# A change to a kernel

A Trainium2 kernel in raw Bass. Each change is traced through the code before it is run; then its result is given, and at the end why.

## The inputs

From the reference program:

~~~python
D_MODEL = 1024
BATCH = 1
SEQ = 256
DEPTH = 2
F32 = jnp.float32
EPS = 1e-6
MEM_LEN = 256
MAX_POS_OFFSET = 1024
SSM_WIDTH = 512
SSM_GROUP = 16
SSM_GROUPS = SSM_WIDTH // SSM_GROUP
SSM_STATE = 64
DT_MIN = 1e-3
DT_MAX = 1e-1
ATT_HEAD_DIM = 64
ATT_SLOTS = 4
DIL_PAIRS = ((128, 1), (512, 4), (2048, 16))
N_DIL = len(DIL_PAIRS)
ATT_HEADS = ATT_SLOTS * N_DIL
ATT_WIDTH = ATT_HEADS * ATT_HEAD_DIM
ATT_OUT = ATT_SLOTS * ATT_HEAD_DIM
BLOCK = 128
ROPE_THETA = 10000.0
X_HEADS = 4
X_HEAD_DIM = 128
X_WIDTH = X_HEADS * X_HEAD_DIM
N_BRANCH = 3
IN_COLS = SSM_WIDTH + 3 * ATT_WIDTH + X_WIDTH + N_BRANCH * D_MODEL
D_FF = 2816
N_EXPERTS = 8
TOP_K = 2
D_FF_EXPERT = 3584
N_DENSE = (DEPTH + 1) // 2
N_MOE = DEPTH // 2
kernel_name = 'hybrid_s5_dilated_memory_moe_block'
~~~

The reference program's inputs, by name, type and shape:

~~~text
x: float32 [1, 256, 1024]
mem: float32 [1, 256, 1024]
positions: int32 [1, 256]
norm_mix: float32 [2, 1024]
w_in: float32 [2, 1024, 6400]
ssm_a_re: float32 [2, 32, 64]
ssm_a_im: float32 [2, 32, 64]
ssm_log_dt: float32 [2, 32]
ssm_b_re: float32 [2, 32, 64, 16]
ssm_b_im: float32 [2, 32, 64, 16]
ssm_c_re: float32 [2, 32, 16, 64]
ssm_c_im: float32 [2, 32, 16, 64]
ssm_d: float32 [2, 512]
ssm_w_glu: float32 [2, 512, 1024]
w_ssm_out: float32 [2, 512, 1024]
att_q_norm: float32 [2, 64]
att_k_norm: float32 [2, 64]
w_att_out: float32 [2, 256, 1024]
norm_mem: float32 [2, 1024]
w_mem_kv: float32 [2, 1024, 1024]
mem_q_norm: float32 [2, 128]
mem_k_norm: float32 [2, 128]
w_mem_out: float32 [2, 512, 1024]
w_o: float32 [2, 1024, 1024]
norm_ffn: float32 [2, 1024]
ffn_w_gate: float32 [1, 1024, 2816]
ffn_w_up: float32 [1, 1024, 2816]
ffn_w_down: float32 [1, 2816, 1024]
moe_w_router: float32 [1, 1024, 8]
moe_w_gate: float32 [1, 8, 1024, 3584]
moe_w_up: float32 [1, 8, 1024, 3584]
moe_w_down: float32 [1, 8, 3584, 1024]
~~~

## The kernel

This version passes the check below. Parts that the changes do not touch are left out, as marked.

~~~python
import math
from contextlib import ExitStack
import numpy as np
import concourse.bass as bass
from concourse import mybir
F32 = mybir.dt.float32
F32R = mybir.dt.float32r
I32 = mybir.dt.int32
ALU = mybir.AluOpType
ACT = mybir.ActivationFunctionType
AX = mybir.AxisListType
P = 128
# ... lines 13 to 21 left out
def decoder_trunk(nc, x_in, mem_in, positions, norm_mix, w_in, a_re, a_im, log_dt, b_re, b_im,
# ... lines 23 to 27 left out
    L = norm_mix.shape[0]
# ... lines 29 to 31 left out
    GROUPS, STATE = a_re.shape[1:]
    GCH = b_re.shape[3]
    SSM = GROUPS * GCH
    KS = SSM // P
    NJ = GROUPS * STATE // P
    HALF = SEQ // 2
    NV = NJ // 4
# ... lines 39 to 44 left out
    AW = HEADS * HD
    XD = g_mq.shape[1]
    XW = w_mem_kv.shape[2] // 2
    XH = XW // XD
    Q0, K0, V0, MQ0, GATE0 = SSM, SSM + AW, SSM + 2 * AW, SSM + 3 * AW, SSM + 3 * AW + XW
# ... lines 50 to 52 left out
    assert SEQ == MEM == 2 * P and 2 * STATE == P and L == 2 and HD == 64 and XD == P
# ... lines 54 to 64 left out
    assert COLS == IN_FULL * BANK + 256 and FF % 256 == 0 and FE % BANK == 0 and NF % 2 == 1
    assert FFN_TILES % H == 0 and MOE_TILES % RM == 0
    ctx = ExitStack()
    sems = {}
    def sem(name):
        if name not in sems:
            sems[name] = ctx.enter_context(nc.semaphore(name))
        return sems[name]
    def buffers(stack):
        return lambda name, shape, dt=F32: stack.enter_context(nc.sbuf_tensor(name, shape, dt))
    with ctx:
# ... lines 76 to 100 left out
        before = sb("before", [P, P])
# ... lines 102 to 111 left out
        half_neg = sb("half_neg", [P, 64])
# ... lines 113 to 137 left out
        bT = mb("bT", [P, NJ // 4, 2, P])
        gT_lo = renamed("gT_lo", [P, KS, SEQ], F32R)
        cT = mb("cT", [P, NJ, 2, 2 * GCH])
# ... lines 141 to 143 left out
        spT = mb("spT", [P, 12, NJ])
        dt16 = mb("dt16", [NJ, 2])
# ... lines 146 to 150 left out
        stat = mb("stat", [P, 8, 4])
        early = ExitStack()
        eb = buffers(early)
        bT2 = eb("bT2", [P, NJ // 4, 2, P])
        cT2 = eb("cT2", [P, NJ, 2, 2 * GCH])
        mT = eb("mT", [P, NJ // 4, P])
# ... lines 157 to 160 left out
        costab = eb("costab", [P, NJ, HALF])
        ahead = ExitStack()
        ab = buffers(ahead)
        sp16_next = ab("sp16_next", [NJ, 12, P])
        b_raw_next = ab("b_raw_next", [P, 2, NJ, GCH])
        b_bar_next = ab("b_bar_next", [P, 2, NJ, 2 * GCH])
        b_tmp_next = ab("b_tmp_next", [P, NJ, GCH])
        b_tmp2_next = ab("b_tmp2_next", [P, NJ, GCH])
        c_raw_next = ab("c_raw_next", [P, 2, 4, P])
        ahead.close()
        sintab = eb("sintab", [P, NJ, HALF])
# ... lines 172 to 256 left out
        TABLE_PIECES = ((0, 4), (4, NJ))
# ... lines 258 to 273 left out
        b_raws = (z[:, 1, GATE0:GATE0 + 2 * NJ * GCH].rearrange("p (r j c) -> p r j c", r=2, j=NJ), b_raw_next[:])
        b_bars = (z[:, 1, GATE0 + 512:GATE0 + 512 + 2 * NJ * 2 * GCH].rearrange(
            "p (r j c) -> p r j c", r=2, j=NJ), b_bar_next[:])
        b_tmps = (z[:, 0, GATE0 + 1024:GATE0 + 1024 + NJ * GCH].rearrange("p (j c) -> p j c", j=NJ), b_tmp_next[:])
        b_tmps2 = (z[:, 0, GATE0 + 1280:GATE0 + 1280 + NJ * GCH].rearrange("p (j c) -> p j c", j=NJ), b_tmp2_next[:])
        b2_bars = (z[:, 1, GATE0 + 1536:GATE0 + 2560].rearrange("p (r j c) -> p r j c", r=2, j=NJ),
                   flat(hT)[:, 0:1024].rearrange("p (r j c) -> p r j c", r=2, j=NJ))
        b2_tmps = tuple([w[:, i * 256:(i + 1) * 256].rearrange("p (j c) -> p j c", j=NJ) for i in range(2)]
                        for w in (z[:, 1, GATE0 + 2560:COLS], flat(hT)[:, 1024:1536]))
        c2_tmps = tuple(w.rearrange("p (j r c) -> p j r c", j=NJ, r=2) for w in (flat(gT), flat(hT)[:, 1024:2048]))
        sp16s = (z[0:NJ, 0, GATE0 + 1536:GATE0 + 1536 + 12 * P].rearrange("j (i s) -> j i s", i=12), sp16_next[:])
        c_raws = (z[:, 0, GATE0:GATE0 + 2 * 4 * P].rearrange("p (r q s) -> p r q s", r=2, q=4), c_raw_next[:])
        def blocks(w, k0, k1, n0, n1):
            return w[k0 * P:k1 * P, n0:n1].rearrange("(k p) n -> p k n", p=P)
        def mix_tiles(l):
# ... lines 289 to 301 left out
            assert len(t) == MIX_TILES
# ... lines 303 to 306 left out
        def tile_uses():
# ... lines 308 to 318 left out
            assert col == COL_TILES and len(uses) == MIX_TILES
            return uses, mid
        USES, MIDDLE = tile_uses()
        assert NG == 3 and 2 * SLOTS * HD == BANK
# ... lines 323 to 333 left out
        wa, wb, wp, wc, *wv = [z[:, i // 3, GATE0 + i % 3 * 4 * SEQ:GATE0 + (i % 3 + 1) * 4 * SEQ]
                           .rearrange("p (s r t) -> p s r t", s=4, r=2) for i in range(6)]
        assert Q0 + AW <= 3 * BANK and Q0 + 2 * AW <= 4 * BANK and MQ0 + XW <= 7 * BANK
# ... lines 337 to 347 left out
        assert MIX_TILES == KV_TILES + OUT_TILE + 9
        assert (SSM_COLS + 1) * BANK >= GATE0 and len(FILL) == UNITS + 2
# ... lines 350 to 361 left out
        lrates = [sem(f"layer_rates_loaded{l}") for l in range(L)]
# ... lines 363 to 368 left out
        def load_rates(queue, l):
            rates = lrates[l]
            queue.dma_start(sp16s[l][:, 0, :], a_re[l].rearrange("(j g) p -> j (g p)", g=2)).then_inc(rates, 16)
            queue.dma_start(sp16s[l][:, 1, :], a_im[l].rearrange("(j g) p -> j (g p)", g=2)).then_inc(rates, 16)
# ... lines 373 to 479 left out
        def _(pool):
            built = sem("pool_chain")
            n = [0]
            def chain(ins):
                n[0] += 1
                ins.then_inc(built, 1)
                pool.wait_ge(built, n[0])
# ... lines 487 to 497 left out
            def second_input(l):
# ... lines 499 to 506 left out
                nc.gpsimd.tensor_tensor(g_re, p, q, ALU.subtract)
                chain(nc.gpsimd.memset(b2_bars[l], 0.0))
                nc.gpsimd.tensor_tensor(p, l_re, f_im, ALU.mult)
                chain(nc.gpsimd.tensor_tensor(q, l_im, f_re, ALU.mult))
                chain(nc.gpsimd.tensor_tensor(g_im, p, q, ALU.add))
                pool.wait_ge(lparams[l], 16 * 6)
                b_raw, (u, w) = b_raws[l], b2_tmps[l]
                g_re, g_im = spread(g_re, 2, GCH), spread(g_im, 2, GCH)
                for r, (p, q, op) in enumerate(((g_re, g_im, ALU.subtract), (g_im, g_re, ALU.add))):
                    nc.gpsimd.tensor_tensor(u, b_raw[:, 0], p, ALU.mult)
                    chain(nc.gpsimd.tensor_tensor(w, b_raw[:, 1], q, ALU.mult))
                    for g in range(2):
                        rows = slice(g * STATE, (g + 1) * STATE)
                        last = nc.gpsimd.tensor_tensor(b2_bars[l][rows, r, :, g * GCH:(g + 1) * GCH], u[rows], w[rows], op)
                    if r == 0:
                        chain(last)
                last.then_inc(sem("b2_bar_ready"), 1)
                pool.wait_ge(sem("b2_bar_ready"), l + 1)
                nc.gpsimd.memset(mT[:], 0.0).then_inc(sem("mT_zero"), 1)
            def second_output(l):
                if l == 0:
                    pool.wait_ge(sem("transposed_used"), batches_to(0, "c"))
                else:
                    pool.wait_ge(sem("next_batch_used"), 3)
                t = c2_tmps[l]
                if l == 0:
                    pool.wait_ge(sem("second_products_ready"), 1)
                else:
                    by_re, by_im = (spread(spread(spT[:, i, :], 2, 2), 3, 2 * GCH) for i in (6, 7))
                    nc.gpsimd.tensor_tensor(cT2[:], cT[:], by_re, ALU.mult)
                    chain(nc.gpsimd.tensor_tensor(t, cT[:], by_im, ALU.mult))
                nc.gpsimd.tensor_tensor(cT2[:, :, 0, :], cT2[:, :, 0, :], t[:, :, 1, :], ALU.add)
                nc.gpsimd.tensor_tensor(cT2[:, :, 1, :], cT2[:, :, 1, :], t[:, :, 0, :], ALU.subtract).then_inc(
                    sem("second_output_ready"), 1)
            nc.gpsimd.memset(half_neg[:], -0.5)
            nc.gpsimd.memset(half_pi[:], math.pi / 2)
            nc.gpsimd.memset(ones[:], 1.0)
            chain(nc.gpsimd.memset(ident[:], 0.0))
            nc.gpsimd.affine_select(out=ident[:], in_=ident[:], compare_op=ALU.not_equal, fill=1.0, base=0,
                                    pattern=[[-1, P]], channel_multiplier=1).then_inc(sem("ident_ready"), 1)
            nc.gpsimd.affine_select(out=before[:], in_=ones[:], compare_op=ALU.is_gt, fill=0.0, base=0,
                                    pattern=[[1, P]], channel_multiplier=-1)
            nc.gpsimd.iota(ramp_i[:], pattern=[[1, SEQ]], base=0, channel_multiplier=0)
            for i in range(HD // 2):
                nc.gpsimd.memset(invf[:, i:i + 1], float(np.float32(10000.0) ** np.float32(-i / (HD // 2))))
            for c in range(C):
                last = nc.gpsimd.iota(dist_i[:, c, :], pattern=[[-1, SEQ]], base=SEQ + c * P, channel_multiplier=1)
            last.then_inc(sem("consts_ready"), 1)
            for c in range(C):
                chain(nc.gpsimd.memset(gmask(c, 0), 0.0))
                chain(nc.gpsimd.affine_select(out=gmask(c, 0), in_=gmask(c, 0), compare_op=ALU.is_ge, fill=NEG,
                                              base=SPAN - c * P, pattern=[[1, (c + 1) * P]], channel_multiplier=-1))
            pool.wait_ge(sem("grid_ready"), 1)
            for c in range(C):
                for g in range(NG):
                    last = nc.gpsimd.affine_select(out=gmask(c, g), in_=gmask(c, g), compare_op=ALU.is_ge, fill=NEG,
                                                   base=c * P, pattern=[[-1, (c + 1) * P]], channel_multiplier=1)
            last.then_inc(sem("mask_ready"), 1)
            ssm_zeros(0)
            pool.wait_ge(sem("x_loaded"), 16)
            load_matrices(nc.gpsimd, 0)
            for l in range(L):
                for qk, g in enumerate((g_q, g_k)):
                    pool.dma_start(gqk[:, l, qk, :], g[l:l + 1, :].to_broadcast([P, HD])).then_inc(params, 16)
            def rsqrt_mean(dst, src, count, of, done, eps=EPS):
                pool.wait_ge(*of)
# ... lines 573 to 578 stand in the diff
                rsqrt_mean(rs[:, 2:2 + C], ss[:, 2:2 + C], D, (sem("x_squared"), 2 * l + 1), sem("x_rs"))
                if l == 0:
                    pool.wait_ge(sem("phase_ready"), 2)
                    second_output(0)
                for v in range(NV):
                    if l == 0 and v == 1:
                        pool.wait_ge(sem("rope_ready"), 1)
                        pool.wait_ge(params, 16 * 2 * L)
                        rotary_gains(0)
                    if v == 2:
                        rsqrt_mean(rm2[:, 1].rearrange("p c h -> p (c h)"), rm[:, 1].rearrange("p c h -> p (c h)"), XD,
                                   (sem("mk_squared"), l + 1), sem("mk_rs"))
                    if v == 3 and l == 0:
                        pool.wait_ge(sem("qk_squared"), 1)
                        chain(nc.gpsimd.tensor_scalar(flat(rqk), flat(rqk), 1.0 / HD, EPS, ALU.mult, ALU.add))
                        for heads, done in ((slice(0, HEADS), "q_rs"), (slice(HEADS, 2 * HEADS), "qk_rs")):
                            nc.gpsimd.tensor_tensor(rqk2[:, :, heads], rqk[:, :, heads],
                                                    half_neg[:, 0:C * HEADS].rearrange("p (c h) -> p c h", c=C),
                                                    ALU.pow).then_inc(sem(done), 1)
                    elif v == 3:
                        rsqrt_mean(flat(rqk2), flat(rqk), HD, (sem("qk_squared"), l + 1), sem("qk_rs"))
                    if v == NV - 1:
                        continue
                    w = wv[v % 2]
                    pool.wait_ge(sem("states_turned"), NV * l + v + 1)
                    nc.gpsimd.tensor_tensor(w[:, :, 0, :], wc[:, :, 0, :], wp[:, :, 1, :], ALU.subtract)
                    nc.gpsimd.tensor_tensor(w[:, :, 1, :], wc[:, :, 1, :], wp[:, :, 0, :], ALU.add).then_inc(
                        sem("states_ready"), 1)
                rsqrt_mean(flat(scale_mq), rm[:, 0].rearrange("p c h -> p (c h)"), 1, (sem("mq_squared"), l + 1),
                           sem("mq_rs"), XD * EPS)
                if l == L - 1:
                    pool.wait_ge(sem("x_squared"), 2 * L)
                    chain(nc.gpsimd.tensor_tensor(ss[:, 2:2 + C], ss[:, 2:2 + C], ss[:, 0:C], ALU.add))
                rsqrt_mean(rs[:, 2:2 + C], ss[:, 2:2 + C], D, (sem("x_squared"), 2 * l + 2), sem("x_rs"))
                if l == 0:
                    load_matrices(nc.gpsimd, 1)
                    ssm_zeros(1)
                    second_input(1)
                    second_output(1)
                    rotary_gains(1)
            def expert_rows():
                pool.wait_ge(sem("memT_scaled"), 1)
                pool.dma_start(gain_row[:], norm_ffn[1:2, :].to_broadcast([P, D])).then_inc(sem("gain_row_loaded"), 16)
                pool.wait_ge(sem("h_ready"), C)
                pool.wait_ge(sem("h_hi_ready"), C)
                chain(nc.gpsimd.iota(token_i[:], pattern=[[P, C]], base=0, channel_multiplier=1))
                chain(nc.gpsimd.tensor_copy(token[:], token_i[:]))
                nc.gpsimd.tensor_scalar(spare_row[:], token[:, 0:1], float(SEQ), None, ALU.add)
                nc.gpsimd.tensor_copy(routes[:, :, :, 0], spread(token[:], 2, NE))
                nc.gpsimd.tensor_copy(routes[:, :, :, 1], ones[:, 0:C * NE].rearrange("p (c e) -> p c e", c=C)).then_inc(
                    sem("route_rows_ready"), 1)
                pool.dma_start(by_rows(sums[0:SEQ]), x[:]).then_inc(sem("sums_set"), 16)
                pool.dma_start(sums[SEQ:SEQ + P], x[:, 0, :]).then_inc(sem("sums_set"), 16)
                def slots(pair):
                    pool.wait_ge(sem("slot_values_taken"), pair + 1)
                    v = slot_values[:, pair % 2]
                    chain(nc.gpsimd.tensor_scalar(row_of[:], v[:, :, 1], -1.0, 1.0, ALU.mult, ALU.add))
                    chain(nc.gpsimd.tensor_tensor(row_of[:], row_of[:], spare_row[:].to_broadcast([P, 2]), ALU.mult))
                    chain(nc.gpsimd.tensor_tensor(row_of[:], row_of[:], v[:, :, 0], ALU.add))
                    if pair > 1:
                        pool.wait_ge(sem("rows_added"), 16 * 2 * (pair - 1))
                    chain(nc.gpsimd.tensor_copy(row_i[:, pair % 2], row_of[:]))
                    nc.gpsimd.tensor_tensor(slot_gate[:, pair % 2], v[:, :, 2], v[:, :, 3], ALU.add).then_inc(
# ... lines 642 to 649 left out
                for e in range(NE - 1):
# ... lines 651 to 661 left out
                    pool.indirect_dma_start(sums, row_index(e), y_rows[:], None, compute_op=ALU.add).then_inc(
# ... lines 663 to 667 left out
        def _(pe):
# ... lines 669 to 738 left out
            def mixer(l):
# ... lines 740 to 752 left out
                def coefficients():
                    batch([sp16s[0][:, i, :] for i in COEFFICIENTS], (sem("ssm_params"), 1))
# ... lines 755 to 788 left out
                def direct_matrix():
# ... lines 790 to 792 left out
                    for j in range(NJ):
# ... lines 794 to 1009 left out
            def dense():
# ... lines 1011 to 1066 left out
                for f in range(2, NF - 1):
                    if f in (3, 5):
                        next_batch([c_raws[1][:, (f - 3) // 2, q, :] for q in range(4)], (lparams[1], 16 * 6))
                    if f == 4:
                        next_batch([sp16s[1][:, i, :] for i in COEFFICIENTS], (sem("ssm_params"), 2))
# ... lines 1072 to 1080 left out
            def experts():
# ... lines 1082 to 1108 left out
                def gather(pair, half, bank=6):
                    pe.wait_ge(sem("dispatch_ready"), pair + 1)
                    pe.wait_ge(sem("h_ready"), C)
                    for k in range(half * KT, (half + 1) * KT):
                        o = ps[:, bank + k % KT // 2, k % 2 * 2 * P:(k % 2 + 1) * 2 * P]
                        for i, part_ in enumerate((h_hi, h_lo)):
                            for c in range(C):
                                last = nc.tensor.matmul(o, part_[:, c, k * P:(k + 1) * P],
# ... lines 1117 to 1235 left out
                def first_gather():
                    pe.wait_ge(sem("dispatch_ready"), 1)
                    pe.wait_ge(sem("h_hi_ready"), C)
                    for half in range(2):
                        for i, part_ in enumerate((h_hi, h_lo)):
                            for c in range(C):
                                if i == 1 and half == 0:
                                    pe.wait_ge(sem("h_ready"), c + 1)
                                for k in range(half * KT, (half + 1) * KT):
                                    o = ps[:, 6 - 2 * half + k % KT // 2, k % 2 * 2 * P:(k % 2 + 1) * 2 * P]
                                    last = nc.tensor.matmul(o, part_[:, c, k * P:(k + 1) * P],
# ... lines 1247 to 1278 left out
        def _(act):
# ... lines 1280 to 1326 left out
            def state_steps(l):
                s = sp16s[l]
                act.wait_ge(sem("angle_ready"), l + 1)
                nc.scalar.activation(s[:, 6, :], s[:, 2, :], ACT.Exp)
                nc.scalar.activation(s[:, 5, :], s[:, 9, :], ACT.Sin, scale=-1.0, bias=half_pi[0:NJ, :])
                nc.scalar.activation(s[:, 8, :], s[:, 4, :], ACT.Sin).then_inc(sem("step_ready"), 1)
            def coefficients_moves(b):
                n = len(COEFFICIENTS)
                return [(spT[:, 0:n, :], b[:, 0:n * NJ].rearrange("p (i j) -> p i j", i=n), 1.0)]
# ... lines 1336 to 1348 left out
            def mixer(l):
                if l > 0:
                    act.wait_ge(sem("x_ready"), l)
                if l == 0:
# ... lines 1353 to 1370 left out
                    act.wait_ge(lrates[l], 16 * 3)
# ... lines 1372 to 1440 left out
                if l == 0:
# ... lines 1442 to 1446 left out
                    for dst, i in ((cT2, 6), (c2_tmps[0], 7)):
                        if i == 7:
                            weights_high(l)
                        for j in range(NJ):
# ... lines 1451 to 1545 left out
                for s in range(UNITS + 2):
# ... lines 1547 to 1551 left out
                    if s < ATT_UNITS:
                        w = NG * (s // SLOTS + 1) * P
                        act.wait_ge(sem("max_ready"), UNITS * l + s + 1)
                        nc.scalar.activation(pr[:, s % 2, 0:w], sc[:, s % 2, 0:w], ACT.Exp, scale=-1.0,
                                             bias=stat[:, s, 0:1], accum_out=stat[:, s, 1:2]).then_inc(
# ... lines 1557 to 1595 left out
                def branch_gate(b, done):
                    o = slice(GATE0 + b * D, GATE0 + (b + 1) * D)
# ... lines 1598 to 1631 left out
            def dense():
# ... lines 1633 to 1674 left out
                act.wait_ge(lrates[1], 16 * 3)
# ... lines 1676 to 1842 left out
        def _(dve):
# ... lines 1844 to 1846 left out
            def chain(ins):
                n[0] += 1
                ins.then_inc(done, 1)
                dve.wait_ge(done, n[0])
            def reduce_angle(r, k, a):
                chain(V.tensor_scalar(k, a, 1 / TWO_PI, ROUND, ALU.mult, ALU.add))
                chain(V.tensor_scalar(k, k, ROUND, None, ALU.subtract))
                chain(V.scalar_tensor_tensor(out=r, in0=k, scalar=-PI_A, in1=a, op0=ALU.mult, op1=ALU.add))
                chain(V.scalar_tensor_tensor(out=r, in0=k, scalar=-PI_B, in1=r, op0=ALU.mult, op1=ALU.add))
                chain(V.scalar_tensor_tensor(out=r, in0=k, scalar=-PI_C, in1=r, op0=ALU.mult, op1=ALU.add))
# ... lines 1857 to 1859 left out
            def weights_low(l, count=1):
                for _ in range(count):
                    m = split_tiles[0]
                    split_tiles[0] += 1
                    n = BASE[l] + m - l * MIX_TILES
                    for half, o in enumerate(TILE_HALVES):
                        dve.wait_ge(sem("mixer_hi_ready"), 2 * m + half + 1)
                        V.tensor_tensor(ring_lo[:, n % R, o], ring[:, n % R, o], hi_m[:, m % 2, o].bitcast(F32),
                                        ALU.subtract).then_inc(sem("mixer_lo_ready"), 1)
            def input_low(l):
# ... lines 1870 to 1872 left out
                for q in range(0, KD, 2):
                    dve.wait_ge(sem("input_hi_ready"), KD // 2 * l + q // 2 + 1)
                    b = ps[:, 4 + (first_batch + q // 2) % 4, :]
                    for i in range(2):
                        last = V.scalar_tensor_tensor(out=xT_lo[:, q + i, :], in0=b[:, i * SEQ:(i + 1) * SEQ],
                                                      scalar=gains[:, 0, l, q + i:q + i + 1],
                                                      in1=in_hi[:, q + i, :].bitcast(F32), op0=ALU.mult, op1=ALU.subtract)
                    last.then_inc(sem("transposed_used"), 1)
            operands = [0]
            def operand_low(dst, k0, k1, batch):
                for q in range(k0, k1, 2):
                    operands[0] += 1
                    dve.wait_ge(sem("xT_hi_ready"), operands[0])
                    b = ps[:, 4 + (batch + q // 2) % 4, :]
                    V.tensor_tensor(dst[1][:, q:q + 2, :], b.rearrange("p (k t) -> p k t", k=2),
                                    dst[0][:, q:q + 2, :].bitcast(F32), ALU.subtract).then_inc(
                                        sem("transposed_used"), 1)
            def memory_low(l, q):
                for k in (q, q + 1):
                    last = V.scalar_tensor_tensor(out=mem_lo[:, k, :], in0=memT[:, k, :], scalar=gains[:, 1, l, k:k + 1],
                                                  in1=xT_hi[:, k, :].bitcast(F32), op0=ALU.mult, op1=ALU.subtract)
                return last
            def scale_rows(dst, src, r0):
                for c in range(C):
                    last = V.tensor_scalar(dst[:, c, :], src[:, c, :], rs[:, r0 + c:r0 + c + 1], None, ALU.mult)
                return last
            def setup():
                dve.wait_ge(sem("par_ready"), 1)
                for q in range(0, KD, 2):
                    dve.wait_ge(sem("memT_hi_ready"), q // 2 + 1)
                    b = ps[:, 4 + q // 2 % 4, :]
                    for i in range(2):
                        last = V.scalar_tensor_tensor(out=mem_lo[:, q + i, :], in0=b[:, i * SEQ:(i + 1) * SEQ],
                                                      scalar=gains[:, 1, 0, q + i:q + i + 1],
                                                      in1=xT_hi[:, q + i, :].bitcast(F32), op0=ALU.mult,
                                                      op1=ALU.subtract)
                    last.then_inc(sem("memT_low"), 1)
                    if q + 2 in (KT, KD):
                        weights_low(0)
            def constants():
                dve.wait_ge(sem("consts_ready"), 1)
                V.tensor_copy(ramp[:], ramp_i[:])
                for c in range(C):
                    for i, g in enumerate((1, 2)):
                        chain(V.tensor_scalar(grid_i[:, i, :], dist_i[:, c, :], DIL[g] - 1, None, ALU.bitwise_and))
                        last = V.tensor_scalar(gmask(c, g), grid_i[:, i, 0:(c + 1) * P], 0, NEG, ALU.is_gt, ALU.mult)
                last.then_inc(sem("grid_ready"), 1)
            def rotary_angles():
                dve.wait_ge(sem("pos_loaded"), 16)
                chain(V.tensor_copy(pos[:], pos_i[:]))
                for c in range(C):
                    last = V.tensor_scalar(turns[:, c, :], invf[:], pos[:, c:c + 1], None, ALU.mult)
                chain(last)
                chain(V.tensor_copy(ang[:], turns[:]))
                reduce_angle(ang[:], turns[:], ang[:]).then_inc(sem("rope_angle_ready"), 1)
            def state_rates(l):
                s = sp16s[l]
                dve.wait_ge(lrates[l], 16 * 3)
                dve.wait_ge(sem("dt_ready"), l + 1)
                dt = spread(dt16[:], 2, STATE)
                for i in range(2):
                    last = V.tensor_tensor(s[:, 2 + i, :].rearrange("j (g p) -> j g p", g=2),
                                           s[:, i, :].rearrange("j (g p) -> j g p", g=2), dt, ALU.mult)
                chain(last)
                reduce_angle(s[:, 4, :], s[:, 9, :], s[:, 3, :]).then_inc(sem("angle_ready"), 1)
# ... lines 1938 to 1944 stand in the diff
                chain(V.tensor_tensor(s[:, 5, :], s[:, 5, :], s[:, 6, :], ALU.mult))
                chain(V.tensor_scalar(s[:, 4, :], s[:, 5, :], 1.0, None, ALU.subtract))
                V.tensor_tensor(s[:, 2, :], s[:, 4, :], s[:, 0, :], ALU.mult)
                V.tensor_tensor(s[:, 9, :], s[:, 8, :], s[:, 1, :], ALU.mult)
                V.tensor_tensor(s[:, 3, :], s[:, 8, :], s[:, 0, :], ALU.mult)
                chain(V.tensor_tensor(s[:, 7, :], s[:, 4, :], s[:, 1, :], ALU.mult))
                V.tensor_tensor(s[:, 2, :], s[:, 2, :], s[:, 9, :], ALU.add)
                chain(V.tensor_tensor(s[:, 3, :], s[:, 3, :], s[:, 7, :], ALU.subtract))
                V.tensor_tensor(s[:, 7, :], s[:, 6, :], s[:, 6, :], ALU.mult)
                V.tensor_tensor(s[:, 0, :], s[:, 0, :], s[:, 0, :], ALU.mult)
                chain(V.tensor_tensor(s[:, 1, :], s[:, 1, :], s[:, 1, :], ALU.mult))
                chain(V.tensor_tensor(s[:, 0, :], s[:, 0, :], s[:, 1, :], ALU.add))
                chain(V.reciprocal(s[:, 0, :], s[:, 0, :]))
                V.tensor_tensor(s[:, 2, :], s[:, 2, :], s[:, 0, :], ALU.mult)
                V.tensor_tensor(s[:, 3, :], s[:, 3, :], s[:, 0, :], ALU.mult).then_inc(sem("ssm_params"), 1)
            def state_matrices(l):
                if l == 0:
                    dve.wait_ge(sem("transposed_used"), batches_to(l, "ssm"))
                else:
                    dve.wait_ge(sem("next_batch_used"), 2)
                dve.wait_ge(lparams[l], 16 * 6)
                dve.wait_ge(sem("zeros_ready"), l + 1)
                f_re, f_im = spread(spT[:, 4, :], 2, GCH), spread(spT[:, 5, :], 2, GCH)
                b_raw, b_bar, b_tmp, b_tmp2 = b_raws[l], b_bars[l], b_tmps[l], b_tmps2[l]
                for r, (p, q, op) in enumerate(((f_re, f_im, ALU.subtract), (f_im, f_re, ALU.add))):
                    V.tensor_tensor(b_tmp, b_raw[:, 0], p, ALU.mult)
                    chain(V.tensor_tensor(b_tmp2, b_raw[:, 1], q, ALU.mult))
                    for g in range(2):
                        rows = slice(g * STATE, (g + 1) * STATE)
                        last = V.tensor_tensor(b_bar[rows, r, :, g * GCH:(g + 1) * GCH], b_tmp[rows], b_tmp2[rows], op)
                    chain(last)
                last = V.memset(stat[:, 0, 3:4], 0.0)
                last.then_inc(sem("b_bar_ready"), 1)
            def even(t):
                return t.rearrange("p (k m) -> p m k", m=2)[:, 0, :]
            def table_turns():
                for j in range(NJ):
                    last = V.tensor_scalar(costab[:, j, :], even(ramp[:]), spT[:, 2, j:j + 1], ROUND, ALU.mult, ALU.add)
                chain(last)
                chain(V.tensor_scalar(flat(costab), flat(costab), ROUND, None, ALU.subtract))
            def table_coarse(l, between=None):
                dve.wait_ge(sem("b2_bar_ready"), l + 1)
                for j in range(NJ):
                    if j == NJ // 2 and between is not None:
                        between()
                    last = V.scalar_tensor_tensor(out=sintab[:, j, :], in0=even(ramp[:]), scalar=spT[:, 3, j:j + 1],
                                                  in1=costab[:, j, :], op0=ALU.mult, op1=ALU.subtract)
                V.tensor_tensor(spT[:, 0, :], spT[:, 2, :], spT[:, 3, :], ALU.subtract)
                chain(last)
                chain(V.memset(stat[:, 0, 3:4], 0.0))
            def table_fine(between=None):
                for j in range(NJ):
                    if j == NJ // 2 and between is not None:
                        between()
                    last = V.scalar_tensor_tensor(out=sintab[:, j, :], in0=even(ramp[:]), scalar=spT[:, 0, j:j + 1],
                                                  in1=sintab[:, j, :], op0=ALU.mult, op1=ALU.add)
                chain(last)
            def table_folds(between=None):
                for j0, j1 in TABLE_PIECES:
                    if j0 > 0 and between is not None:
                        between()
                    s_ = table(sintab, j0, j1)
                    chain(V.tensor_scalar(s_, s_, 0.4999999, -0.4999999, ALU.min, ALU.max))
                    V.scalar_tensor_tensor(out=table(costab, j0, j1), in0=s_, scalar=-1.0, in1=s_,
                                           op0=ALU.mult, op1=ALU.max).then_inc(sem("phase_ready"), 1)
            def ssm_setup(l):
                if l > 0:
                    dve.wait_ge(sem("x_ready"), l)
                    weights_low(l)
                    input_low(l)
# ... lines 2015 to 2023 stand in the diff
                weights_low(l)
                table_turns()
                weights_low(l)
                rotary_angles()
                table_coarse(l, lambda: weights_low(l))
                table_fine(lambda: weights_low(l))
                table_folds(lambda: weights_low(l))
            def ssm(l):
                if l > 0:
                    weights_low(l)
                for v in range(NV):
                    if v < 2:
                        dve.wait_ge(sem("rotation_ready"), 2 * l + v + 1)
                    cos, sin = costab[:, 4 * v:4 * v + 4, :], sintab[:, 4 * v:4 * v + 4, :]
                    bu = ps[:, 4:8, SEQ:2 * SEQ].rearrange("p s (r t) -> p s r t", r=2)
                    dve.wait_ge(sem("bu_done"), NV * l + v + 1)
                    V.tensor_tensor(wa[:], bu, spread(cos, 2, 2), ALU.mult)
                    last = V.tensor_tensor(wb[:], bu, spread(sin, 2, 2), ALU.mult)
                    last.then_inc(sem("bu_used"), 1)
                    weights_low(l)
                    dve.wait_ge(sem("bu_used"), NV * l + v + 1)
                    w = wv[v % 2]
                    if v >= 2:
                        dve.wait_ge(sem("y_done"), NV * l + v - 1)
                    V.tensor_tensor(w[:, :, 0, :], wa[:, :, 0, :], wb[:, :, 1, :], ALU.add)
                    chain(V.tensor_tensor(w[:, :, 1, :], wa[:, :, 1, :], wb[:, :, 0, :], ALU.subtract))
                    if v > 0:
                        dve.wait_ge(sem("states_ready"), NV * l + v)
                    if l == 0 and v > 0:
                        skip_path(l, v - 1)
                    for s, j in enumerate(visit_groups(v)):
                        for r in range(2):
                            last = V.tensor_tensor_scan(wp[:, s, r, :], spT[:, 1, j:j + 1].to_broadcast([P, HALF]),
                                                        w[:, s, r, :], 0.0, ALU.mult, ALU.add)
                    n[0] += 1
                    last.then_inc(done, 1)
                    weights_low(l)
                    if l > 0 and v > 0:
                        skip_path(l, v - 1)
                    dve.wait_ge(done, n[0])
                    V.tensor_tensor(wc[:], wp[:], spread(cos, 2, 2), ALU.mult)
                    V.tensor_tensor(wp[:], wp[:], spread(sin, 2, 2), ALU.mult).then_inc(sem("states_turned"), 1)
                dve.wait_ge(sem("states_turned"), NV * (l + 1))
                V.tensor_tensor(w[:, :, 0, :], wc[:, :, 0, :], wp[:, :, 1, :], ALU.subtract)
                V.tensor_tensor(w[:, :, 1, :], wc[:, :, 1, :], wp[:, :, 0, :], ALU.add).then_inc(sem("states_ready"), 1)
                if l > 0:
                    weights_low(l)
            def skip_path(l, q):
                dve.wait_ge(sem("y_done"), NV * l + q + 1)
                if q == 0:
                    dve.wait_ge(params, 16 * 2 * L)
                V.scalar_tensor_tensor(out=gT[:, q, :], in0=uT[:, q, :], scalar=dsk[:, l, q:q + 1],
                                       in1=ps[:, 6 + q % 2, 0:SEQ], op0=ALU.mult,
                                       op1=ALU.add).then_inc(sem("y_used"), 1)
            def attention_inputs(l):
                dve.wait_ge(sem("rgain_ready"), l + 1)
                dve.wait_ge(sem("states_turned"), NV * (l + 1))
                a, b = turned[:, 0], turned[:, 1]
                a_, b_ = (t.rearrange("p c (h d) -> p c h d", d=HD) for t in (a, b))
                lo_, hi_ = slice(0, HD // 2), slice(HD // 2, HD)
                def rotate(i, rows=range(C)):
                    dve.wait_ge(sem("columns_used"), COL_TILES * l + 2 + (3, 4)[i])
# ... lines 2086 to 2097 left out
                    V.tensor_tensor(by_head[:, some, :, lo_], a_[:, some, :, lo_], b_[:, some, :, hi_], ALU.subtract)
                    return V.tensor_tensor(by_head[:, some, :, hi_], b_[:, some, :, lo_], a_[:, some, :, hi_], ALU.add)
# ... lines 2100 to 2104 left out
                if l == 0:
                    weights_low(l)
                if l == 0:
                    rotate(0).then_inc(sem("qk_ready"), 1)
                    skip_path(l, NV - 1)
                    weights_low(l)
                    dve.wait_ge(sem("qk_ready"), 1)
                else:
                    chain(rotate(0))
                    weights_low(l)
# ... lines 2115 to 2120 left out
                else:
                    chain(rotate(1))
                    weights_low(l)
                    norm(1)
                weights_low(l)
            def attention(l):
                def take(u):
# ... lines 2128 to 2134 left out
                    chain(V.reciprocal(stat[:, u, 2:3], stat[:, u, 1:2]))
                    return V.tensor_scalar(oatt[:, c, s * HD:(s + 1) * HD], ps[:, 5, 2 * P:2 * P + HD],
                                           stat[:, u, 2:3], None, ALU.mult)
                if l == 0:
                    dve.wait_ge(sem("mask_ready"), 1)
                for s in range(UNITS + 2):
# ... lines 2141 to 2145 left out
                    if s < ATT_UNITS:
# ... lines 2147 to 2151 left out
                        last = V.scalar_tensor_tensor(
                            out=sc[:, s % 2, 0:w], in0=ps[:, 4:6, :].rearrange("p b n -> p (b n)")[:, col:col + w],
                            scalar=-HD ** -0.5, in1=mask[:, c * NG * P:c * NG * P + w], op0=ALU.mult, op1=ALU.subtract)
                        last.then_inc(sem("slot_used"), 1)
                        dve.wait_ge(sem("slot_used"), (UNITS + 2) * l + s + 1)
                        V.tensor_reduce(stat[:, s, 0:1], sc[:, s % 2, 0:w], AX.X, ALU.min).then_inc(sem("max_ready"), 1)
# ... lines 2158 to 2168 left out
                    if s < AHEAD - BEFORE_KEYS[l]:
                        weights_low(l)
                    if s == GLU_AT // 2:
                        dve.wait_ge(sem("gT_hi_ready"), l + 1)
                        V.tensor_tensor(flat(gT_lo), flat(gT), flat(gT_hi).bitcast(F32), ALU.subtract).then_inc(
                            sem("glu_operand_ready"), 1)
                    if s == GLU_AT + 2 - BEFORE_KEYS[l]:
# ... lines 2176 to 2180 left out
                        V.memset(stat[:, 0, 3:4], 0.0).then_inc(sem("glu_done"), 1)
                    if s >= 1 and FILL[s - 1 + BEFORE_KEYS[l]:][:1] == [("transposes", 0)]:
                        dve.wait_ge(sem("soT_hi_ready"), l + 1)
                        pair = 2 * ((SOUT_COL - 1) % 2)
                        V.tensor_tensor(flat(soT_lo), ps[:, pair:pair + 2, :].rearrange("p b n -> p (b n)"),
                                        flat(soT_hi).bitcast(F32), ALU.subtract).then_inc(sem("columns_used"), 1)
            cols = [0]
            def gate_of(b, half):
                return z[:, :, GATE0 + b * D + half * BANK:GATE0 + b * D + (half + 1) * BANK]
# ... lines 2190 to 2196 left out
            def add_branch(b, half):
                o = slice(half * BANK, (half + 1) * BANK)
                dve.wait_ge(sem("columns_used"), cols[0])
                last = V.tensor_tensor(merged[:, :, o], merged[:, :, o], gate_of(b, half), ALU.add)
# ... lines 2201 to 2204 left out
            def residual(l, half):
# ... lines 2206 to 2209 left out
                V.tensor_tensor(x[:, :, o], ps[:, pair:pair + 2, :], x[:, :, o], ALU.add).then_inc(
# ... lines 2211 to 2213 left out
            def last_residual():
                pair = 2 * (cols[0] % 2)
                dve.wait_ge(sem("first_rows_mixed"), 1)
                V.tensor_tensor(x[:, 0, BANK:D], ps[:, pair, :], x[:, 0, BANK:D], ALU.add)
                dve.wait_ge(sem("columns_done"), cols[0] + 1)
                for q in range(2):
                    o = slice(q * BANK // 2, (q + 1) * BANK // 2)
                    xo = x[:, 1, BANK:D][:, o]
                    V.tensor_tensor(xo, ps[:, pair + 1, o], xo, ALU.add).then_inc(sem("x_last_parts"), 1)
            def merge(l):
                cols[0] = COL_TILES * l + FIRST_OUT
                weights_low(l)
# ... lines 2226 to 2229 left out
                weights_low(l)
                gated(0, 1)
                weights_low(l)
# ... lines 2233 to 2235 left out
                weights_low(l)
# ... lines 2237 to 2240 left out
                weights_low(l)
# ... lines 2242 to 2245 left out
                weights_low(l)
                operand_low(xT, KT, KD, batches_to(l, "mem_out"))
                weights_low(l, 2)
                residual(l, 0)
            def lo_part(src, m, shift):
                dve.wait_ge(sem("hi_ready"), m + 1 + shift)
                last = V.tensor_tensor(lo[:, m % H, :], src, hi[:, m % H, :].bitcast(F32), ALU.subtract)
                last.then_inc(sem("lo_ready"), 1)
            def act_low(a, hi_=aT_hi, lo_=aT_lo, bank=2):
                dve.wait_ge(sem("aT_hi_ready"), a)
                V.tensor_tensor(lo_[:, 0:BANK], ps[:, bank, :], hi_[:, 0:BANK].bitcast(F32), ALU.subtract).then_inc(
# ... lines 2257 to 2261 left out
            def dense():
# ... lines 2263 to 2265 left out
                for half in range(2):
# ... lines 2267 to 2269 left out
                    for q in range(half * KT, (half + 1) * KT, 2):
                        dve.wait_ge(sem("hT_hi_ready"), q // 2 + 1)
                        for i in range(2):
                            b = ps[:, 4 + (batches_to(0, "merged") + q // 2) % 4, i * SEQ:(i + 1) * SEQ]
                            last = V.scalar_tensor_tensor(out=hT_lo[:, q + i, :], in0=b,
                                                          scalar=gains[:, 2, 0, q + i:q + i + 1],
                                                          in1=hT_hi[:, q + i, :].bitcast(F32), op0=ALU.mult,
                                                          op1=ALU.subtract)
# ... lines 2278 to 2303 left out
                for f in range(2, NF - 1):
                    step(f, f - 1)
                    if f == 2:
                        state_coefficients(1)
# ... lines 2308 to 2323 left out
                weights_low(1, 2)
                dve.wait_ge(sem("split_used"), FFN_TILES)
                for c in range(C):
                    last = V.tensor_tensor(x[:, c, :], ps[:, 4 + 2 * c:6 + 2 * c, :].rearrange("p b n -> p (b n)"),
                                           x[:, c, :], ALU.add)
                last.then_inc(sem("x_ready"), 1)
                dve.wait_ge(sem("x_ready"), 1)
            def route():
                V.memset(slot_of[:], 0.0)
                V.tensor_scalar(slot_ramp[:], ramp[:, 0:P], 1.0, None, ALU.add)
# ... lines 2334 to 2349 left out
                chain(V.tensor_tensor(cmp_[:, 0], cmp_[:, 0], cmp_[:, 1], ALU.add))
                chain(V.tensor_reduce(rank[:], cmp_[:, 0], AX.X, ALU.add))
# ... lines 2352 to 2354 left out
                V.tensor_tensor(lg[:], lg[:], spread(rstat[:, 0:2], 2, NE), ALU.subtract).then_inc(
# ... lines 2356 to 2358 left out
                chain(V.scalar_tensor_tensor(out=slot_of[:, :, 0:NE],
                                             in0=ps[:, 3, 0:C * NE].rearrange("p (c e) -> p c e", c=C), scalar=1.0,
                                             in1=sel[:].bitcast(F32), op0=ALU.add, op1=ALU.mult))
# ... lines 2362 to 2366 left out
            def normed_rows_low(c):
                dve.wait_ge(sem("x_rs"), 2 * L)
                dve.wait_ge(sem("h_hi_ready"), c + 1)
                V.scalar_tensor_tensor(out=h_lo[:, c, :], in0=x[:, c, :], scalar=rs[:, 2 + c:3 + c],
                                       in1=h_hi[:, c, :].bitcast(F32), op0=ALU.mult, op1=ALU.subtract).then_inc(
                                           sem("h_ready"), 1)
            def route_weights():
                dve.wait_ge(sem("routes_exp"), 1)
                chain(V.tensor_tensor(gate[:], lg[:], sel[:].bitcast(F32), ALU.mult))
                chain(V.tensor_reduce(rstat[:, 2:4], gate[:], AX.X, ALU.add))
# ... lines 2377 to 2379 left out
                V.tensor_tensor(routes[:, :, :, 3], gate[:], routes[:, :, :, 2].bitcast(F32), ALU.subtract).then_inc(
                    sem("routes_ready"), 1)
            def experts():
# ... lines 2383 to 2394 left out
                def first_low(half):
                    for k in range(half * KT, (half + 1) * KT):
# ... lines 2397 to 2401 left out
                        last = V.scalar_tensor_tensor(out=xe_lo[:, k], in0=ps[:, 6 - 2 * half + k % KT // 2, o:o + P],
                                                      scalar=gains[:, 2, 1, k:k + 1], in1=xe_hi[:, k].bitcast(F32),
                                                      op0=ALU.mult, op1=ALU.subtract)
# ... lines 2405 to 2410 left out
                def gathered_low(e, odd, half):
                    k = slice(half * KT, (half + 1) * KT)
                    dve.wait_ge(sem("xe_hi_ready"), 2 * e + 1 + half)
                    V.tensor_tensor(xe_lo[:, k], xe[:, k, odd * P:(odd + 1) * P], xe_hi[:, k].bitcast(F32),
                                    ALU.subtract).then_inc(sem("xe_ready"), 1)
                def split(p, e):
                    lo_part(expert_tile(p), FFN_TILES + p, MOE_TILES * e)
                def add_rows(e_here, e, order=ADD_BY_ROWS):
                    ci = combines_before(e)
                    dve.wait_ge(sem("added"), 4 * ci + 1)
                    for i, (c, half) in enumerate(order):
                        o = slice(half * BANK, (half + 1) * BANK)
                        dve.wait_ge(sem("combined"), 4 * ci + i + 1)
                        V.scalar_tensor_tensor(x[:, c, o], ps[:, ADD_BANKS[2 * c + half], :],
                                               gate[:, c, bass.ds(e_here, 1)], x[:, c, o], ALU.mult,
                                               ALU.add).then_inc(sem("added"), 1)
# ... lines 2427 to 2432 left out
                def taken_low(e, half):
                    k = slice(half * KT, (half + 1) * KT)
                    dve.wait_ge(sem("xe_hi_ready"), 2 * e + 1 + half)
                    V.tensor_tensor(xe_lo[:, k], ps[:, 6 + half, :].rearrange("p (k t) -> p k t", t=P),
                                    xe_hi[:, k].bitcast(F32), ALU.subtract).then_inc(sem("xe_ready"), 1)
                def expert(e_here, pair, odd, first_one, last_one, scattered=False):
# ... lines 2439 to 2490 left out
                    if last_one:
                        rest = slice(BANK, D)
                        dve.wait_ge(sem("y_half_hi_ready"), e // NE + 1)
                        V.tensor_tensor(y_lo[:, 0:BANK], y[:, 0:BANK], y_hi[:, 0:BANK].bitcast(F32),
                                        ALU.subtract).then_inc(sem("y_half_ready"), 1)
                    dve.wait_ge(sem("y_hi_ready"), ci + 1)
                    V.tensor_tensor(y_lo[:, rest], y[:, rest], y_hi[:, rest].bitcast(F32),
                                    ALU.subtract).then_inc(sem("y_ready"), 1)
# ... lines 2499 to 2543 left out
                with dve.If(busiest > P):
                    dve.wait_ge(sem("stored"), 16 * 2)
                    V.tensor_scalar(slot_of[:], slot_of[:], float(P), None, ALU.subtract).then_inc(sem("slots_moved"), 1)
# ... lines 2547 to 2580 left out
~~~

## The check

Each version is built for the chip and then run in the instruction-level simulator with its race detector on. The run must end, and the outputs must be finite and agree with the reference within bounds. A version can fail by a data race, a semaphore race, a deadlock, NaN or inf, wrong values, a read of memory that it has not written, or a refusal by the build. The simulator fills memory that was never written with NaN and refuses most reads of bytes that still belong to an earlier tile. The race detector takes semaphore waits and drains, with what follows from them, as order. Queue order serves between TensorE's matmuls and transposes, except in the row-tile case below; on another engine it does not order a compute instruction's write after an earlier compute instruction's read, whatever the distance. It also counts as data races, when nothing orders them, two engines on one PSUM bank and 32-partition quadrant, reads included; two matmuls from different row tiles of one tiling mode into one bank and quadrant; and two Pool instructions in which different Q7 cores both read or both write the same 16 partitions, the cores being counted from each operand's start partition. A wait on an engine's compute instruction covers its earlier compute instructions. Most reads of SBUF or PSUM bytes last written under another tensor's name are refused, padding included.

## Change 1, to the kernel above

~~~diff
--- before.py
+++ after.py
@@ -573,6 +573,27 @@
                 chain(nc.gpsimd.tensor_scalar(src, src, 1.0 / count, eps, ALU.mult, ALU.add))
                 nc.gpsimd.tensor_tensor(dst, src, half_neg[:, 0:src.shape[1]], ALU.pow).then_inc(done, 1)
             rsqrt_mean(rs[:, 0:C], ss[:, 0:C], D, (sem("mem_squared"), 1), sem("mem_rs"))
+            def first_coefficients():
+                s = sp16s[0]
+                G = nc.gpsimd
+                pool.wait_ge(sem("rates_ready"), 1)
+                pool.wait_ge(sem("step_ready"), 1)
+                G.tensor_tensor(s[:, 8, :], s[:, 8, :], s[:, 6, :], ALU.mult)
+                chain(G.tensor_tensor(s[:, 5, :], s[:, 5, :], s[:, 6, :], ALU.mult))
+                chain(G.tensor_scalar(s[:, 4, :], s[:, 5, :], 1.0, None, ALU.subtract))
+                G.tensor_tensor(s[:, 2, :], s[:, 4, :], s[:, 0, :], ALU.mult)
+                G.tensor_tensor(s[:, 9, :], s[:, 8, :], s[:, 1, :], ALU.mult)
+                G.tensor_tensor(s[:, 3, :], s[:, 8, :], s[:, 0, :], ALU.mult)
+                chain(G.tensor_tensor(s[:, 7, :], s[:, 4, :], s[:, 1, :], ALU.mult))
+                G.tensor_tensor(s[:, 2, :], s[:, 2, :], s[:, 9, :], ALU.add)
+                chain(G.tensor_tensor(s[:, 3, :], s[:, 3, :], s[:, 7, :], ALU.subtract))
+                G.tensor_tensor(s[:, 7, :], s[:, 6, :], s[:, 6, :], ALU.mult)
+                G.tensor_tensor(s[:, 0, :], s[:, 0, :], s[:, 0, :], ALU.mult)
+                chain(G.tensor_tensor(s[:, 1, :], s[:, 1, :], s[:, 1, :], ALU.mult))
+                chain(G.tensor_tensor(s[:, 0, :], s[:, 0, :], s[:, 1, :], ALU.add))
+                G.tensor_tensor(s[:, 2, :], s[:, 2, :], s[:, 0, :], ALU.divide)
+                G.tensor_tensor(s[:, 3, :], s[:, 3, :], s[:, 0, :], ALU.divide).then_inc(sem("ssm_params"), 1)
+            first_coefficients()
             for l in range(L):
                 if l == 0:
                     second_input(0)
@@ -1938,7 +1959,10 @@
                 chain(V.tensor_scalar(s[:, 10, :], s[:, 4, :], 1 / TWO_PI, None, ALU.mult))
                 chain(V.tensor_scalar(s[:, 11, :], s[:, 10, :], ROUND_FINE, None, ALU.add))
                 chain(V.tensor_scalar(s[:, 11, :], s[:, 11, :], ROUND_FINE, None, ALU.subtract))
+                if l == 0:
+                    V.memset(stat[:, 0, 3:4], 0.0).then_inc(sem("rates_ready"), 1)
             def state_coefficients(l):
+                assert l > 0
                 s = sp16s[l]
                 dve.wait_ge(sem("step_ready"), l + 1)
                 V.tensor_tensor(s[:, 8, :], s[:, 8, :], s[:, 6, :], ALU.mult)
@@ -2015,9 +2039,7 @@
                     weights_low(l, 4)
                     return
                 state_rates(l)
-                weights_low(l)
-                state_coefficients(l)
-                weights_low(l)
+                weights_low(l, 2)
                 input_low(l)
                 weights_low(l)
                 state_matrices(l)
~~~

### Trace

1. Hunks in order.
- Pool, after the `mem_rs` `rsqrt_mean`: new `first_coefficients()` waits `rates_ready` ≥ 1 and `step_ready` ≥ 1, works on rows 0 to 9 of `sp16s[0]`, increments `ssm_params`, and uses `ALU.divide` in place of reciprocal and multiply.
- DVE `state_rates`: for l = 0 a memset of `stat[:, 0, 3:4]` increments the new `rates_ready`.
- DVE `state_coefficients`: `assert l > 0`.
- DVE `ssm_setup`: the call `state_coefficients(l)` goes, and two `weights_low(l)` become `weights_low(l, 2)`.

2. Operands. `sp16s[0]` is `z[0:NJ, 0, GATE0 + 1536:...]`; NJ = 32·64/128 = 16, so each operand is [16, 128] in SBUF from partition 0. Pool touches no PSUM here. All new Pool instructions start at partition 0 on 16 partitions, hence Q7 core 0 alone; no second core reads or writes those partitions in these operands. `ALU.pow` is already a Pool tensor_tensor operation here; the Trainium skill does not say whether `divide` is accepted on Pool. That remains a small build risk, not a shown fault.

3. Does Pool see inputs that are complete? Rows 0 and 1 come by DMA on `lrates`; DVE waits `lrates[l], 16 * 3` before `rates_ready`, so the wait carries it. Rows 6, 5 and 8 come from ACT: Exp to 6, Sin to 5, then Sin to 8 with `.then_inc(sem("step_ready"), 1)`. A wait on the last covers the earlier two. Closed by the two waits at the head of the function.

4. Does Pool overwrite a row that another engine still reads? Row 4 is read by ACT's last Sin and by DVE's `s[:, 10, :]` operation; row 2 by Exp; row 9 by the Sin with `half_pi`; row 3 by DVE's `reduce_angle`. ACT's reads end before `step_ready`. DVE's are chained before the memset that gives `rates_ready`. Rows 10 and 11 are not touched by Pool, and their final chained write also precedes the memset. All of these close.

5. Hazards inside the Pool sequence, by group.
- 8 = 8·6, then 5 = 5·6 with a chain: both complete.
- 4 = 5 − 1, chained.
- 2 = 4·0, 9 = 8·1, 3 = 8·0, 7 = 4·1: four different destinations, none of them an input of another; the chain on the last covers the rest.
- 2 += 9, 3 −= 7, chained on the second.
- 7 = 6·6, 0 = 0·0, 1 = 1·1: the readers of 7, 0 and 1 ended at an earlier chain; chained again.
- 0 += 1, chained; then 2 /= 0 and 3 /= 0, different destinations, both reading row 0.
No read of an uncompleted write and no write after an open read exists. `chain` counts `built` in issue order, so helpers before and after stay consistent.

6. Values. The old block formed 1/(a² + b²) in row 0 and multiplied rows 2 and 3 by it; the new one divides them by a² + b². Row 7 is the square of row 6 in both. Row 0 ends as the sum rather than its reciprocal. Does something transpose row 0? `COEFFICIENTS` is left out. The printed consumers of `spT` are named for rates, angles, the f pair and scaled quantities; `spT[:, 0, :]` is overwritten by DVE in `table_coarse` before `table_fine` uses it. Layer 1 still holds the reciprocal in row 0 and uses the same consumers, so row 0 would have to be consumed somewhere unseen to matter; no printed line does.

7. `ssm_params` now has two incrementing engines. PE waits 1 in `coefficients()` and 2 in `next_batch`. Could DVE's layer-1 increment meet the first wait? DVE reaches `state_coefficients(1)` in `dense()` at f = 2, after `state_matrices(0)`, which waits `transposed_used` for the batches up to "ssm". Those include PE transposes of the coefficients, issued after PE's wait for value 1. The second increment therefore follows the first wait. `step_ready` likewise: its second increment needs `angle_ready` 2, made by DVE after `state_matrices(0)` too.

8. Lost waits on DVE. The removed block waited `step_ready` 1. Later DVE writes into this region: `wb` covers GATE0 + 1024 to 2048 and `wp` 2048 to 3072 of z row 0, over `sp16s[0]` at 1536 to 3072. They occur in `ssm(0)`, after the `transposed_used` wait of step 7, hence after PE's reads and Pool's last increment. `b_tmps` and `b_tmps2` end at offset 1536, touching nothing. Closed.

9. The new memset and `stat[:, 0, 3:4]`. The next printed write to it is the memset in `state_matrices`; between them lies memset → `rates_ready` → Pool → `ssm_params` → PE → `transposed` → ACT → `transposed_used` → DVE. It is ordered. The column is written, not read, so no foreign bytes are consumed. It follows a chained DVE operation, so its increment covers complete rates.

10. Deadlock. Pool waits `grid_ready`, `x_loaded` and `mem_squared` before the new function. `grid_ready` comes from DVE `constants()`, which also writes the `ramp` used by `table_turns` inside `ssm_setup`; no call to it stands inside `ssm_setup`, so it precedes `state_rates`. `rates_ready` is issued before either weights tile, and inside `state_steps` ACT waits only for `angle_ready` before it gives `step_ready`. PE then takes `ssm_params`. The place that increments `mem_squared` is left out: if ACT did it after its coefficient moves, a cycle would form, but no printed line shows that. Running `weights_low(0, 2)` uses the same tiles in the same order; DVE's coefficients no longer stand between them, and Pool makes `ssm_params` regardless of whether DVE is held on `mixer_hi_ready`. ACT and PE thus get that value no later on DVE's account.

11. The assert: the only printed remaining call is `state_coefficients(1)`, so it holds.

12. Weighing. No fault follows from the printed lines. The riskiest new access is Pool's write of rows 2, 3, 4 and 9 over ACT and DVE reads, closed by `pool.wait_ge(sem("rates_ready"), 1)` and `pool.wait_ge(sem("step_ready"), 1)`. Residual risks are the unseen `mem_squared` producer and `divide` on Pool. The forecast is a pass.

Verdict before the run: it passes the check (chance of passing: 79 in 100).

### Result

The version was refused by the build.

~~~text
AssertionError: tensor_tensor on nc.gpsimd: divide with in0 dt.float32, in1 dt.float32 and out dt.float32 has no Pool-engine datapath: with a floating-point out the Pool engine runs only pow, or add, subtract and mult on floating-point inputs (neuron-cc: NCC_IBIR766 "the Pool engine only supports pow/add/subtract/mult for float TensorTensor", or NCC_IXCG966 / NCC_IXCG083 when in0 is a 32- or 64-bit integer); use nc.vector.tensor_tensor
  line 2600, in kernel: decoder_trunk(nc, *args)
  line 479, in decoder_trunk: @block.gpsimd
  line 596, in _: first_coefficients()
  line 594, in first_coefficients: G.tensor_tensor(s[:, 2, :], s[:, 2, :], s[:, 0, :], ALU.divide)
~~~

## Trying a fix

The build refuses line 594, `G.tensor_tensor(s[:, 2, :], s[:, 2, :], s[:, 0, :], ALU.divide)`, called at line 596: with a floating-point out, Pool has only pow, and add, subtract and mult on floating-point inputs. All three operands are float32. Step 2 left this as a small risk. The change brought in the operator; the next line, for row 3, has the same slip. A repair has to divide both rows by row 0, the sum of squares, with permitted operations. `rsqrt_mean` already raises to `half_neg` by `ALU.pow` on Pool, so x^-0.5 multiplied by itself gives 1/x. `half_neg` has 64 columns and the row 128, so one column is broadcast. Two chains order the in-place steps. Moving the division to DVE would return coefficient work that the change takes from it.

~~~diff
--- before.py
+++ after.py
@@ -592,6 +592,8 @@
                 chain(G.tensor_tensor(s[:, 1, :], s[:, 1, :], s[:, 1, :], ALU.mult))
                 chain(G.tensor_tensor(s[:, 0, :], s[:, 0, :], s[:, 1, :], ALU.add))
-                G.tensor_tensor(s[:, 2, :], s[:, 2, :], s[:, 0, :], ALU.divide)
-                G.tensor_tensor(s[:, 3, :], s[:, 3, :], s[:, 0, :], ALU.divide).then_inc(sem("ssm_params"), 1)
+                chain(G.tensor_tensor(s[:, 0, :], s[:, 0, :], half_neg[0:NJ, 0:1].to_broadcast([NJ, P]), ALU.pow))
+                chain(G.tensor_tensor(s[:, 0, :], s[:, 0, :], s[:, 0, :], ALU.mult))
+                G.tensor_tensor(s[:, 2, :], s[:, 2, :], s[:, 0, :], ALU.mult)
+                G.tensor_tensor(s[:, 3, :], s[:, 3, :], s[:, 0, :], ALU.mult).then_inc(sem("ssm_params"), 1)
             first_coefficients()
             for l in range(L):
~~~

Both divides go, and only operations that the message permits remain. `half_neg` is written before an early Pool chain, and every new operand starts at partition 0. Row 0 again holds the reciprocal, with a few roundings more. The chains add two to `built` and to its counter alike. The refusal may have hidden a run fault: the unseen producer of `mem_squared` could close a cycle, or the memset of `stat` could meet another use. A pass is more likely. Chance of passing: 77 in 100.

The patched version passed the check.

The run confirms that the build accepts `pow` with the broadcast column of `half_neg`, and that order and values hold in the check; it was not run on a chip. The patch cures the fault for the check. It keeps the coefficients on Pool, and gives up the direct division for two chained steps more and further roundings. The squaring was not tested apart from the rest, nor were other exponents.

## Why change 1 failed

The rule that decides comes from the message: a Pool `tensor_tensor` with a floating-point out accepts `pow`, and `add`, `subtract` and `mult` on floating-point inputs, but not `divide`. Before the change layer 0 formed the inverse with `V.reciprocal` on the Vector engine and then multiplied, so neither the rule nor this operator met these rows.

On a chip. The build refuses this version, so no program exists and nothing reaches a chip.

The trace in hindsight. Step 2 met the fault and let it go. The use of `ALU.pow` on Pool shows nothing about another operator, and the step filed `divide` as "a small build risk". Step 12 repeated the risk and still forecast a pass.

The printed code gave a hint, though no proof: the printed Pool `tensor_tensor` calls in the passing kernel use only `mult`, `add`, `subtract` and `pow`, and its mean-square scales go through `half_neg` and `ALU.pow`. Both reciprocals that are printed, `chain(V.reciprocal(s[:, 0, :], s[:, 0, :]))` and the one on `stat`, stand on the Vector engine. Among the `tensor_tensor` operators of the change, `divide` was the one new to Pool. That pointed to the line to doubt; the rule itself is first stated in the message.

The build stopped before the ordering arguments of the other steps were put to the test. The patched version keeps the waits and the increments that they rest on, and it passed; the cycle through `mem_squared` that step 10 thought possible did not show.

To carry over. When a change moves elementwise work with a floating-point output to the Pool engine, check each `tensor_tensor` operator by itself: the message allows there only `pow`, or `add`, `subtract` and `mult` on floating-point inputs.
